# A change to a kernel

A Trainium2 kernel in raw Bass. Each change is traced through the code before it is run; then its result is given, and at the end why.

## The inputs

From the reference program:

~~~python
D_MODEL = 1024
BATCH = 1
SEQ = 256
DEPTH = 2
HEAD_DIM = 64
N_MEM = 256
MEM_HEADS = 4
CROSS_WIDTH = MEM_HEADS * HEAD_DIM
MIX_WIDTH = 12 * HEAD_DIM
ATTN_WIDTH = MIX_WIDTH + CROSS_WIDTH
EPS = 1e-6
NEG = -1e30
MLA_HEADS = 12
MLA_Q_RANK = 384
MLA_KV_RANK = 256
MLA_NOPE = 64
MLA_ROPE = 32
MLA_V = 64
MLA_QK = MLA_NOPE + MLA_ROPE
ROPE_THETA = 10000.0
Q_BLOCK = 128
MLA_IN = MLA_Q_RANK + MLA_KV_RANK + MLA_ROPE + CROSS_WIDTH
SWA_Q_HEADS = 12
SWA_KV_HEADS = 4
SWA_GROUP = SWA_Q_HEADS // SWA_KV_HEADS
WINDOW = 128
SWA_IN = (SWA_Q_HEADS + 2 * SWA_KV_HEADS) * HEAD_DIM + CROSS_WIDTH
D_FF = 4 * D_MODEL
N_MLA_LAYERS = (DEPTH + 1) // 2
N_SWA_LAYERS = DEPTH // 2
CHUNK = 64
CONV_WIDTH = D_MODEL // 2
LRU_WIDTH = D_MODEL // 2
CONV_GROUPS = CONV_WIDTH // HEAD_DIM
LRU_HEADS = LRU_WIDTH // HEAD_DIM
SHORT_CONV_K = 3
LRU_CONV_K = 4
RG_C = 8.0
SB_HEADS = D_MODEL // HEAD_DIM
D_FF_2 = ((8 * D_MODEL // 3 + 255) // 256) * 256
N_MOD = 6
def setup_inputs(seed=0):
    out = dict(first_inputs(seed))
    for name, value in second_inputs(seed + 1).items():
        if name != "x":
            out[name + "_2"] = value
    return out
def setup_inputs(seed=0):
    import zlib
    import numpy as np
    out = dict(_drawn_inputs(seed))
    spreads = {}
    factors = {'attn_norm_g': 6.198,
     'mem_norm_g': 8.0,
     'mla_q_norm_g': 8.0,
     'mla_kv_norm_g': 8.0,
     'swa_sinks': 14.894,
     'l0_mix_norm_2': 4.887,
     'l0_conv_b_b_2': 45.053,
     'l0_rg_a_b_2': 64.0,
     'l0_rg_x_b_2': 64.0,
     'l0_ffn_norm_2': 26.592,
     'l1_mix_norm_2': 149.292,
     'l1_q_norm_2': 200.0,
     'l1_k_norm_2': 200.0,
     'l1_ffn_norm_2': 37.253}
    for name, (base, spread) in spreads.items():
        noise = np.random.default_rng([zlib.crc32(name.encode()), seed]).standard_normal(out[name].shape)
        drawn = base * np.exp(spread * noise) if base else spread * noise
        out[name] = __import__('jax').numpy.asarray(drawn.astype(out[name].dtype))
    for name, factor in factors.items():
        out[name] = (out[name] * factor).astype(out[name].dtype)
    return out
~~~

## The kernel

This version passes the check below. Parts that the changes do not touch are left out, as marked.

~~~python
from contextlib import ExitStack
import math
import concourse.bass as bass
from concourse import mybir
F32 = mybir.dt.float32
F32R = mybir.dt.float32r
I32 = mybir.dt.int32
ALU = mybir.AluOpType
ACT = mybir.ActivationFunctionType
AX = mybir.AxisListType
P = 128
T = 256
NT = T // P
D = 1024
KD = D // P
# ... lines 16 to 19 left out
MLA_HEADS, QR, KVR, ROPE = 12, 384, 256, 32
# ... lines 21 to 25 left out
FF = 4 * D
GB = 256
SLOT = KD * BANK
# ... lines 29 to 41 left out
SHAPES = {"w_uq": (3, MLA_HEADS * QK), "w_ukv": (2, MLA_HEADS * 2 * HD), "swa": (KD, 384),
          "ffn_down0": (11, 256), "ffn_down1": (11, 256)}
SHAPE = [SHAPES.get(name, (KD, BANK)) for name, slots, _, _ in STREAM for _ in range(slots)]
SHAPE[FIRST_SLOT["w_in"] + 1] = (KD, QR + KVR + ROPE + CROSS - BANK)
# ... lines 46 to 52 left out
NORMS = [("mem", KD), ("attn0", KD), ("qn", 3), ("kvn", 2), ("mlp0", KD), ("attn1", KD), ("mlp1", KD),
         ("final", KD), ("mix0", KD), ("ffn0", KD), ("mix1", KD), ("ffn1", KD)]
MODULATED = {"mix0": (0, 0), "ffn0": (0, 1), "mix1": (1, 0), "ffn1": (1, 1)}
NORM_AT = {name: k for k, (name, _) in enumerate(NORMS)}
def squares(c):
    return 4 if c == KD else 1
def pieces(c):
    if c == KD:
        return [[0], [1], [2, 3], [4, 5], [6, 7]]
    return [list(range(a, min(a + 2, c))) for a in range(0, c, 2)]
NORM_SQ = [sum(squares(c) for name, c in NORMS[:k] if name != "mix0") for k in range(len(NORMS) + 1)]
SPLIT_NORMS = [c if name != "final" else 0 for name, c in NORMS]
NORM_PIECES = [sum(len(pieces(c)) for c in SPLIT_NORMS[:k]) for k in range(len(NORMS) + 1)]
ADA_GROUP = {"w_o0": 0, "up0": 1, "down0": 5, "swa": 9, "w_o1": 10, "up1": 11, "down1": 15, "gate_up0": 19}
HIDDEN_BEFORE = {"0": 0, "1": 16, "ffn0": 32, "ffn1": 43}
HEADS = [("mla", 0, h) for h in range(MLA_HEADS)] + [("cross", 0, h) for h in range(MEM_HEADS)] \
# ... lines 69 to 74 stand in the diff
    return hc % (MLA_HEADS + MEM_HEADS) % 3
def build(nc, a, out):
    ctx = ExitStack()
    with ctx:
        def sb(name, shape, dt=F32):
            return ctx.enter_context(nc.sbuf_tensor(name, shape, dt))
        def sem(name):
            return ctx.enter_context(nc.semaphore(name))
        raw = sb("raw", [P, 2, SLOT])
        w_hi = sb("w_hi", [P, 2, SLOT], F32R)
        w_lo = sb("w_lo", [P, 2, SLOT], F32R)
        ada_raw = sb("ada_raw", [P, 2, 2, BANK])
        xT = sb("xT", [P, KD, T])
        h_hi = sb("h_hi", [P, KD, T], F32R)
        gained_sq = nc.alloc_sbuf_tensor_at("gained_sq", [P, KD, T], F32, offset=nc.sbuf_base - 4 * KD * T)
        h_lo = sb("h_lo", [P, KD, T], F32R)
        h_full = nc.alloc_sbuf_tensor_at("h_full", [P, KD, T], F32, offset=nc.sbuf_base - 4 * KD * T)
# ... lines 92 to 99 left out
        modg = sb("modg", [P, 2, 2, KD])
# ... lines 101 to 110 left out
        silu_c = sb("silu_c", [P, KD])
# ... lines 112 to 116 left out
        def at(name, first, shape, dt=F32):
            return nc.alloc_sbuf_tensor_at(name, shape, dt, offset=arena_at + 4 * first)
        rows_mem = at("rows_mem", 3648, [P, NT, D])
        rows_x = at("rows_x", 5952, [P, NT, D])
        memT = at("memT", 8256, [P, KD, T])
        sq = at("sq", 10304, [P, KD, T])
# ... lines 123 to 139 left out
        sq_c = at("sq_c", 9792, [P, 3, T])
        cq_hi = at("cq_hi", 10560, [P, 3, T], F32R)
        cq_lo = at("cq_lo", 11328, [P, 3, T], F32R)
        ckv_hi = at("ckv_hi", 12096, [P, 2, T], F32R)
        ckv_lo = at("ckv_lo", 12608, [P, 2, T], F32R)
        cqT = at("cqT", 13120, [P, 3, T])
        ckvT = at("ckvT", 13888, [P, 2, T])
        rope_tmp = at("rope_tmp", 9792, [P, 4, NT, MLA_HEADS, HALF])
# ... lines 148 to 155 stand in the diff
        swa_v = at("swa_v", 2048, [P, NT, 4 * HD])
        qx1 = at("qx1", 2560, [P, 2, T])
        probs1 = at("probs1", 3072, [P, 3, BANK])
        probsT1 = at("probsT1", 8192, [P, 3, BANK])
        dist = at("dist", 4608, [P, 3 * P])
        alibi = at("alibi", 4992, [P, 2, 384])
        swa_kT_swapped = at("swa_kT_swapped", 12352, [P, 2, T])
        o_rows1 = at("o_rows1", 5760, [P, NT, D])
# ... lines 164 to 177 left out
        sb_qT = at("sb_qT", 6144, [P, KD, T])
        sb_kT = at("sb_kT", 8192, [P, KD, T])
# ... lines 180 to 186 left out
        ps = ctx.enter_context(nc.psum_tensor("ps", [P, 8, BANK], F32))
        NORM_BANK, ADA_BANK = 6, 7
        GAINED_BANK = 5
        SCORE_BANKS, TURNED_BANKS = (2, 3, 0), (4, 5, 1)
        vec_loaded, mem_loaded, x_loaded, pos_loaded = sem("vec_loaded"), sem("mem_loaded"), sem("x_loaded"), sem("pos_loaded")
        rg_loaded = sem("rg_loaded")
        raw_loaded = [sem("raw_loaded0"), sem("raw_loaded1")]
        split_hi, split_lo = sem("split_hi"), sem("split_lo")
# ... lines 195 to 200 stand in the diff
        vec_cols, resid_ready = sem("vec_cols"), sem("resid_ready")
        norm_sq, norm_sum, norm_total = sem("norm_sq"), sem("norm_sum"), sem("norm_total")
        gained = sem("gained")
        norm_var, norm_y, norm_h, norm_hi, norm_lo = (sem("norm_var"), sem("norm_y"), sem("norm_h"),
                                                      sem("norm_hi"), sem("norm_lo"))
        lam_log, decay_rates, gqk_ready, dist_ready = sem("lam_log"), sem("decay_rates"), sem("gqk_ready"), sem("dist_ready")
        angles, sines, rope_done = sem("angles"), sem("sines"), sem("rope_done")
        scores, biased, exped, probs_turned, probs_copied, heads_done, o_copied = (
            sem("scores"), sem("biased"), sem("exped"), sem("probs_turned"), sem("probs_copied"),
            sem("heads_done"), sem("o_copied"))
        alibi_ready, sink_arg, sink_exp = sem("alibi_ready"), sem("sink_arg"), sem("sink_exp")
        mix_turned, mix_full, mix_hi, mix_lo = sem("mix_turned"), sem("mix_full"), sem("mix_hi"), sem("mix_lo")
        hid_sq, hid_hi, hid_lo = sem("hid_sq"), sem("hid_hi"), sem("hid_lo")
        xr_ready, gates, gates_out, decay, tanh_done, gain_sq, gain = (
            sem("xr_ready"), sem("gates"), sem("gates_out"), sem("decay"), sem("tanh_done"), sem("gain_sq"), sem("gain"))
        qk_sq, qk_var, qk_y, qk_scaled, qk_turned, qk_out = (
            sem("qk_sq"), sem("qk_var"), sem("qk_y"), sem("qk_scaled"), sem("qk_turned"), sem("qk_out"))
        z_ready, z_soft, sp_ready, sp_masked, u_ready, sums_ready, logw_ready, w_exped, w_masked = (
            sem("z_ready"), sem("z_soft"), sem("sp_ready"), sem("sp_masked"), sem("u_ready"), sem("sums_ready"),
            sem("logw_ready"), sem("w_exped"), sem("w_masked"))
        q_out, k_out, qk_banks = sem("q_out"), sem("k_out"), sem("qk_banks")
        out_copied, stored = [sem("out_copied0"), sem("out_copied1")], sem("stored")
# ... lines 223 to 228 left out
        def ring(buf, slot, kc, cols):
            return buf[:, slot, 0:kc * cols].rearrange("p (c n) -> p c n", c=kc)
        class Slot:
            def __init__(self, phase, j, i=None, step=0):
                n = FIRST_SLOT[phase] + j
                grow = (lambda per, first: first) if i is None else (lambda per, first: i * (step * per) + first)
                self.slot = n % 2
                self.first = n < 2
                self.kc, self.cols = SHAPE[n]
                self.words = self.kc * self.cols
# ... lines 239 to 243 left out
        def turn(phase, j, i=None, step=0):
            return FIRST_TURN[phase] + j if i is None else i * step + (FIRST_TURN[phase] + j)
# ... lines 246 to 258 left out
        for key, name in (("rga_b", "l0_rg_a_b_2"), ("rgx_b", "l0_rg_x_b_2")):
            load_rows(rows_a, a[name].rearrange("(c two) j -> c (two j)", two=2), COL_A[key])
# ... lines 261 to 264 left out
        for key, name in (("gq", "l1_q_norm_2"), ("gk", "l1_k_norm_2")):
            for half in range(2):
                vector_loads.append((rows_b[COL_B[key]:COL_B[key] + 1, half * HD:(half + 1) * HD],
                                     a[name].rearrange("(o d) -> o d", o=1)))
        @block.sync
        def _(sp):
            def load(s, src):
                if not s.first:
                    sp.wait_ge(split_lo, s.free)
                kc = s.kc
                to, cut = ring(raw, s.slot, kc, s.cols), kc // 2
                sp.dma_start(to[:, 0:cut, :], src[:, 0:cut, :]).then_inc(raw_loaded[s.slot], 16)
                sp.dma_start(to[:, cut:kc, :], src[:, cut:kc, :]).then_inc(raw_loaded[s.slot], 16)
# ... lines 278 to 291 left out
            def load_columns(phase, w, slots, order=None):
                for j in range(slots):
                    at_block = order[j] if order else j
                    load(Slot(phase, j), k_major(w)[:, :, at_block * BANK:(at_block + 1) * BANK])
            def load_mlp(l):
# ... lines 297 to 300 left out
                with sp.Fori(0, 2) as i:
                    for j in range(4):
                        load(Slot(f"down{l}", j, i, 4), w_down[:, j * KD:(j + 1) * KD, bass.ds(i * BANK, BANK)])
            def load_ffn(l):
                gate, up, down = (k_major(a[f"l{l}_ffn_w_{x}_2"]) for x in ("gate", "up", "down"))
                def load_pair(s, first):
                    both = ring(raw, s.slot, KD, 2 * GB)
                    sp.wait_ge(split_lo, s.free)
                    sp.dma_start(both[:, :, 0:GB], gate[:, :, bass.ds(first, GB)]).then_inc(raw_loaded[s.slot], 16)
                    sp.dma_start(both[:, :, GB:2 * GB], up[:, :, bass.ds(first, GB)]).then_inc(raw_loaded[s.slot], 16)
# ... lines 311 to 314 left out
                with sp.Fori(0, 4) as i:
                    for j in range(2):
                        load(Slot(f"ffn_down{l}", j, i, 2), down[:, j * 11:(j + 1) * 11, bass.ds(i * 256, 256)])
            load_columns("w_o0", a["w_o"][0], 2)
# ... lines 319 to 321 left out
            load_columns("w_o1", a["w_o"][1], 2)
# ... lines 323 to 335 left out
        def _(pool):
# ... lines 337 to 349 left out
            for f in range(HALF):
                last = nc.gpsimd.memset(inv_freq[:, f:f + 1], float(10000.0 ** (-(f * 2.0) / ROPE)))
            last.then_inc(consts, 1)
            ada = [k_major(a[f"l{l}_ada_w_2"]) for l in range(2)]
            def ada_load(l, slot, group, quarter, m):
                if not (isinstance(m, int) and m < 2):
                    pool.wait_ge(ada_step, m * 2 - 2)
                pool.dma_start(ada_raw[:, slot, :, :], ada[l][:, 2 * quarter:2 * quarter + 2, group])\
                    .then_inc(ada_loaded[slot], 16)
            def ada_loads(first, last):
                cut = 12 * (first // 12)
                with pool.Fori(first, last) as g:
# ... lines 362 to 364 left out
            def ada_pair(group, half):
                for u in range(2):
                    at_group = slice(group % 12 * BANK, (group % 12 + 1) * BANK)
                    ada_load(group // 12, u, at_group, 2 * half + u, 4 * group + 2 * half + u)
# ... lines 369 to 383 left out
            pool.wait_ge(parts_done, parts_through(FIRST_SLOT["lru_in"] - 1))
            step(nc.gpsimd.memset(rg_w[:, :, :, :], 0.0), 8)
            for g, w in enumerate((a["l0_rg_a_w_2"], a["l0_rg_x_w_2"])):
                for half in range(2):
                    pool.dma_start(rg_w[half * HD:(half + 1) * HD, g, :, half * HD:(half + 1) * HD],
                                   w.rearrange("(b two) i j -> two i b j", two=2)[half]).then_inc(rg_loaded, 16)
            ada_loads(19, 23)
            ada_pair(23, 1)
            pool.wait_ge(parts_done, parts_through(FIRST_SLOT["qkv"] - 1))
# ... lines 393 to 399 left out
            mask = strict[:, :].unsqueeze(1).to_broadcast([P, 2, P])
# ... lines 401 to 415 left out
        def wait_pair(eng, name, q):
# ... lines 417 to 420 left out
            elif name == "mix1":
                for b in range(2):
                    eng.wait_ge(acc_out[b], turn("ffn_down0", q) + 1)
            elif name in ("qn", "kvn"):
                wait_source(eng, name)
            else:
                phase = {"mlp0": "w_o0", "attn1": "down0", "mlp1": "w_o1", "final": "down1", "ffn0": "lru_out",
                         "ffn1": "sb_out"}[name]
                eng.wait_ge(acc_out[q % 2], turn(phase, q // 2) + 1)
        def wait_source(eng, name):
# ... lines 431 to 434 left out
            else:
                last = {"qn": turn("w_in", 0), "kvn": turn("w_in", 1), "mlp0": turn("w_o0", 1), "attn1": turn("down0", 1),
                        "mlp1": turn("w_o1", 1), "final": turn("down1", 1), "ffn0": turn("lru_out", 1),
                        "mix1": turn("ffn_down0", 3), "ffn1": turn("sb_out", 1), "out": turn("ffn_down1", 3)}[name]
                eng.wait_ge(acc_out[0], last + 1)
                eng.wait_ge(acc_out[1], last + 1)
# ... lines 441 to 449 left out
        def _(act):
            steps = [0]
            def link(ins):
                steps[0] += 1
                ins.then_inc(act_step, 1)
                act.wait_ge(act_step, steps[0])
            def split(s, halves=(0, 1)):
                act.wait_ge(raw_loaded[s.slot], s.loaded)
                if not s.first:
                    act.wait_ge(parts_done, s.used)
                for half in halves:
                    cut = slice(half * s.words // 2, (half + 1) * s.words // 2)
                    nc.scalar.activation(w_hi[:, s.slot, cut], raw[:, s.slot, cut], ACT.Copy).then_inc(split_hi, 1)
            def norm(name, used=None, before_parts=None, meanwhile=None):
# ... lines 464 to 485 left out
                if used is not None:
                    before_parts()
                    act.wait_ge(parts_done, used)
# ... lines 489 to 499 left out
            def acc(b, cols=BANK):
                return ps[:, b, 0:cols]
            def wait_part(s, b):
                act.wait_ge(parts_done, wait_count(s, b))
# ... lines 504 to 525 left out
            nc.scalar.activation(silu_c[:, :], col_a[:, COL_A["c"]:COL_A["c"] + KD], ACT.Silu).then_inc(sines, 1)
# ... lines 527 to 535 left out
            for g in range(3):
                act.wait_ge(parts_done, Slot("w_uq", 0).before + 2 * g + 1)
# ... lines 538 to 541 left out
            for g in range(3):
                act.wait_ge(parts_done, Slot("w_ukv", 0).before + 2 * g + 1)
# ... lines 544 to 579 left out
            def heads(first, last):
                for hc in range(first, last + 1):
                    if hc < last:
# ... lines 583 to 596 left out
            def mlp(l):
                norm(f"mlp{l}")
                split(Slot(f"up{l}", 1))
                for j in range(8):
                    s = Slot(f"up{l}", j)
                    for b in range(2):
# ... lines 603 to 606 left out
                        act.wait_ge(acc_out[b], turn(f"up{l}", j) + 1)
                        nc.scalar.activation(full, full, ACT.Square).then_inc(hid_sq, 1)
                        act.wait_ge(hid_sq, 16 * l + 2 * j + b + 1)
                        nc.scalar.activation(a_hi[:, at_pair, :], full, ACT.Copy).then_inc(hid_hi, 1)
                    split(Slot(f"up{l}", j + 2))
                for j in range(7):
                    split(Slot(f"down{l}", j + 2))
# ... lines 614 to 616 left out
            for j in range(4):
                wait_part(Slot("swa", j), 0)
                two = acc(0).rearrange("p (c t) -> p c t", c=2)
                if j < 2:
                    nc.scalar.activation(swa_qT[:, 3 * j:3 * j + 2, :], two, ACT.Copy, scale=-HD ** -0.5).then_inc(acc_out[0], 1)
                elif j == 2:
                    nc.scalar.activation(swa_kT_swapped[0:HD, :, :], two[HD:P], ACT.Copy)
                    nc.scalar.activation(swa_kT_swapped[HD:P, :, :], two[0:HD], ACT.Copy)
                    nc.scalar.activation(swa_kT[:, :, :], two, ACT.Copy).then_inc(acc_out[0], 1)
                else:
                    nc.scalar.activation(qx1[:, :, :], two, ACT.Copy, scale=-HD ** -0.5).then_inc(acc_out[0], 1)
# ... lines 628 to 664 left out
            act.wait_ge(parts_done, parts_through(FIRST_SLOT["lru_in"] + 4))
            for n, q in enumerate(LRU_PAIRS):
                if q < 2:
                    act.wait_ge(acc_out[q], turn("lru_in", 4) + 1)
# ... lines 669 to 674 left out
            def ffn(l):
# ... lines 676 to 678 left out
                for j in range(11):
# ... lines 680 to 682 left out
                    act.wait_ge(acc_out[1], turn(f"gate_up{l}", j) + 1)
                    nc.scalar.activation(a_hi[:, at_pair, :], a_full[:, at_pair, :], ACT.Copy).then_inc(hid_hi, 1)
# ... lines 685 to 694 left out
            def qk_rows(j):
                part, half = j // 2, j % 2
                for b in range(2):
# ... lines 698 to 701 left out
                    nc.scalar.activation(sb_rows[:, part, b, half * BANK:(half + 1) * BANK], acc(b), ACT.Copy).then_inc(acc_out[b], 1)
                    if part < 2:
                        if j >= 1:
                            act.wait_ge(qk_var, j)
                        act.wait_ge(acc_out[b], turn("qkv", j) + 1)
                        nc.scalar.activation(sb_sq[:, b, :], sb_rows[:, part, b, half * BANK:(half + 1) * BANK], ACT.Square).then_inc(qk_sq, 1)
# ... lines 708 to 750 left out
        def _(dve):
            steps = [0]
            def link(ins):
                steps[0] += 1
                ins.then_inc(dve_step, 1)
                dve.wait_ge(dve_step, steps[0])
            def split(s, halves=(0, 1)):
                for half in halves:
                    cut = slice(half * s.words // 2, (half + 1) * s.words // 2)
                    dve.wait_ge(split_hi, s.split + (half + 1))
                    nc.vector.tensor_tensor(w_lo[:, s.slot, cut], raw[:, s.slot, cut], w_hi[:, s.slot, cut].bitcast(F32),
# ... lines 762 to 771 left out
            def norm(name, used=None, summed=False, before_low=None, meanwhile=None):
# ... lines 773 to 776 left out
                if c == KD:
# ... lines 778 to 791 left out
                if name in gains:
                    cols, key, first = gains[name]
                    gain_of = lambda ch: cols[:, COL_A[key] + first + ch:COL_A[key] + first + ch + 1]
# ... lines 795 to 808 left out
                for q, chunks in enumerate(pieces(c)):
# ... lines 810 to 812 left out
                    if used is not None and q == 1:
                        before_low()
                        dve.wait_ge(parts_done, used)
# ... lines 816 to 822 left out
            def final_and_mix0():
# ... lines 824 to 845 left out
                def low(q):
                    dve.wait_ge(norm_hi, NORM_PIECES[k2] + q + 1)
                    for ch in pieces(KD)[q]:
# ... lines 849 to 854 left out
                for q, chunks in enumerate(pieces(KD)):
# ... lines 856 to 863 left out
                low(len(pieces(KD)) - 1)
            def wait_part(s, b):
                dve.wait_ge(parts_done, wait_count(s, b))
            def two(bank):
                return ps[:, bank, :].rearrange("p (c t) -> p c t", c=2)
            def sum_before(following, j, b):
                if (j, b) == (1, 0) and following:
                    sum_squares(following)
            def add_to_residual(phase, j, following=None):
                for b in range(2):
# ... lines 874 to 880 stand in the diff
                    wait_part(Slot(phase, j), b)
                    for ch in range(2):
                        x = xT[:, 4 * j + 2 * b + ch, :]
                        g = 16 + 4 * j + 2 * b + ch
                        ins = nc.vector.scalar_tensor_tensor(x, ps[:, b, ch * T:(ch + 1) * T], mod[:, l, g:g + 1], x,
                                                             ALU.mult, ALU.add)
                    ins.then_inc(acc_out[b], 1)
                    sum_before(following, j, b)
            for q in range(4):
                dve.wait_ge(turned, 1 + q)
                nc.vector.tensor_copy(memT[:, 2 * q:2 * q + 2, :], two(2 + q)).then_inc(unturned, 1)
# ... lines 892 to 921 left out
            def mem_values(l, values):
                wait_part(Slot("mem", l), 1)
                nc.vector.tensor_copy(values[:, :, :], two(1)).then_inc(acc_out[1], 1)
# ... lines 925 to 941 left out
            for g in range(3):
                dve.wait_ge(parts_done, Slot("w_uq", 0).before + 2 * g + 2)
# ... lines 944 to 947 left out
            def rope(src, to, heads):
                c, sn = (x[:, :, :].unsqueeze(2).to_broadcast([P, NT, heads, HALF]) for x in (cosT, sinT))
# ... lines 950 to 956 left out
            for g in range(3):
                dve.wait_ge(parts_done, Slot("w_ukv", 0).before + 2 * g + 2)
# ... lines 959 to 961 left out
                if g == 0:
                    dve.wait_ge(sines, 3)
                    dve.wait_ge(acc_out[1], turn("w_uq", 2) + 1)
                    rope(krow[:, :, :].unsqueeze(2), krot[:, :, :].unsqueeze(2), 1)
                    dve.wait_ge(acc_out[0], turn("w_uq", 2) + 1)
                    rope(q_rows[:, :, :, HD:QK], q_rows[:, :, :, HD:QK], MLA_HEADS)
            nc.vector.tensor_copy(k_rows[:, :, :, HD:QK],
                                  krot[:, :, :].unsqueeze(2).to_broadcast([P, NT, MLA_HEADS, ROPE])).then_inc(rope_done, 1)
# ... lines 970 to 973 left out
            def bias_head(hc):
                kind, l, h = HEADS[hc]
                g, j, bank = hc // 4, hc % 4, SCORE_BANKS[lane(hc)]
# ... lines 977 to 979 left out
                if kind == "cross":
                    nc.vector.tensor_reduce(negmax[:, g, :, j], two(bank), AX.X, ALU.min).then_inc(biased, 1)
# ... lines 982 to 987 left out
                for t, cut in enumerate((slice(0, P), slice(P, 3 * P))):
                    ins = nc.vector.tensor_tensor_reduce(p[:, cut], ps[:, bank, cut], bias[:, cut], 1.0, start, ALU.add,
                                                         ALU.min, negmax[:, g, t, j:j + 1])
                ins.then_inc(biased, 1)
            def group_out(g, rows_to, first):
# ... lines 993 to 998 left out
                nc.vector.tensor_tensor(rows_to[:, :, first:first + 4 * HD].rearrange("p t (h d) -> p t h d", h=4),
                                        ps[:, 6 + g % 2, :].rearrange("p (t h d) -> p t h d", t=NT, h=4),
                                        rsum[:, :, :].unsqueeze(3).to_broadcast([P, NT, 4, HD]), ALU.mult).then_inc(o_copied, 1)
                dve.wait_ge(o_copied, g + 1)
            def heads(first, last, rows_to, begun=0):
                for hc in range(first, last + 2):
                    if hc < last:
# ... lines 1006 to 1009 left out
                        if hc % 4 == 3 and HEADS[hc][0] == "swa":
# ... lines 1011 to 1013 left out
                            nc.vector.tensor_tensor(sinkexp[:, :, :], negmax[:, g, :, :],
                                                    sink[:, h:h + 4].unsqueeze(1).to_broadcast([P, NT, 4]), ALU.add)\
# ... lines 1016 to 1024 left out
            def ada_unit(m, slot, quarter, loads):
                dve.wait_ge(ada_loaded[slot], loads)
                for q in range(2):
                    w, c = ada_raw[:, slot, q, :], silu_c[:, 2 * quarter + q:2 * quarter + q + 1]
# ... lines 1029 to 1034 left out
            def ada_units(phase, j, i=None):
                slot_no = 2 * ADA_GROUP[phase] + j
# ... lines 1037 to 1043 left out
            def ada_keep(first, last):
                ada_group_done(last)
                link(nc.vector.tensor_copy(ada_cols[:, 4 * first:4 * last], ps[:, ADA_BANK, 4 * first:4 * last]))
            def modulation(l):
                c = COL_B[f"ada_b{l}"]
                link(nc.vector.tensor_tensor(mod[:, l, :], ada_cols[:, 48 * l:48 * (l + 1)], col_b[:, c:c + 48], ALU.add))
                for q, key in enumerate((f"mix{l}", f"ffn{l}")):
                    ins = nc.vector.scalar_tensor_tensor(modg[:, l, q, :], mod[:, l, 8 + 24 * q:16 + 24 * q], 1.0,
                                                         col_a[:, COL_A[key]:COL_A[key] + KD], ALU.add, ALU.mult)
                link(ins)
            heads(0, 16, o_rows0)
            mix_low(0, [two(2 + q) for q in range(4)])
# ... lines 1056 to 1061 left out
            def mlp(l):
                ada_group_done(ADA_GROUP[f"w_o{l}"] + 1)
                norm(f"mlp{l}", summed=True)
                split(Slot(f"up{l}", 1))
                def hidden(i):
                    grow = (lambda per, first: first) if i is None else (lambda per, first: i * per + first)
                    for j in range(2):
                        for b in range(2):
                            at_pair = slice(4 * j + 2 * b, 4 * j + 2 * b + 2) if i is None else bass.ds(i * 8 + (4 * j + 2 * b), 2)
                            dve.wait_ge(hid_hi, grow(4, HIDDEN_BEFORE[str(l)] + 2 * j + b + 1))
                            nc.vector.tensor_tensor(a_lo[:, at_pair, :], a_full[:, at_pair, :],
                                                    a_hi[:, at_pair, :].bitcast(F32), ALU.subtract).then_inc(hid_lo, 1)
# ... lines 1074 to 1079 left out
                for j in range(8):
                    ada_units(f"down{l}", j)
                    if j % 4 == 3:
                        add_to_residual(f"down{l}", j // 4, following=("attn1", "final")[l])
                    if j < 7:
                        split(Slot(f"down{l}", j + 2))
                ada_group_done(ADA_GROUP[f"down{l}"] + 4)
# ... lines 1087 to 1109 left out
            mix_low(1, [two(2 + q) for q in range(4)])
# ... lines 1111 to 1121 left out
            def conv(to, src, taps, cols, key, bias=None, signal=None):
                for k in range(taps):
                    for c in range(4):
                        w = cols[:, key + 4 * k + c:key + 4 * k + c + 1]
# ... lines 1126 to 1135 left out
            for b in range(2):
                dve.wait_ge(acc_out[b], turn("lru_in", 0) + 1)
# ... lines 1138 to 1141 left out
            for b in range(2):
                wait_part(Slot("lru_in", 2), b)
                cut = slice(2 * b, 2 * b + 2)
                dve.wait_ge(acc_out[b], turn("lru_in", 1) + 1)
                nc.vector.tensor_tensor(conv_in[:, cut, 2:2 + T], gate_c[:, cut, :], two(b), ALU.mult).then_inc(acc_out[b], 1)
                dve.wait_ge(acc_out[b], turn("lru_in", 2) + 1)
# ... lines 1148 to 1161 left out
            dve.wait_ge(acc_out[0], turn("lru_in", 3) + 1)
            dve.wait_ge(acc_out[1], turn("lru_in", 3) + 1)
# ... lines 1164 to 1167 left out
            for q in range(2):
                wait_part(Slot("lru_in", 4), q)
                cut = slice(2 * q, 2 * q + 2)
                nc.vector.tensor_tensor(y_mix[:, cut, :], y_mix[:, cut, :], two(q), ALU.mult).then_inc(acc_out[q], 1)
# ... lines 1172 to 1176 left out
            def ffn(l):
                norm(f"ffn{l}", summed=True)
                split(Slot(f"gate_up{l}", 1))
                def hidden(j, i=None):
# ... lines 1181 to 1186 left out
                    dve.wait_ge(parts_done, s.before + 2)
                    dve.wait_ge(acc_out[0], grow(turn(f"gate_up{l}", j) + 1))
                    nc.vector.tensor_tensor(full, full, two(1), ALU.mult).then_inc(acc_out[1], 1)
                    dve.wait_ge(hid_hi, grow(HIDDEN_BEFORE[f"ffn{l}"] + j + 1))
                    nc.vector.tensor_tensor(a_lo[:, at_pair, :], full, a_hi[:, at_pair, :].bitcast(F32),
                                            ALU.subtract).then_inc(hid_lo, 1)
                    split(ahead)
                def add(i):
                    for b in range(2):
                        dve.wait_ge(parts_done, i * 4 + (Slot(f"ffn_down{l}", 1).before + b + 1))
                        if isinstance(i, int):
# ... lines 1198 to 1205 stand in the diff
                for j in (8, 9, 10):
                    hidden(j)
                if l == 0:
                    ada_keep(19, 24)
                    modulation(1)
                with dve.Fori(0, 3) as i:
                    split(Slot(f"ffn_down{l}", 2, i, 2))
# ... lines 1213 to 1221 left out
            for j in range(6):
                if j < 4:
                    part, half = j // 2, j % 2
# ... lines 1225 to 1235 left out
                    for b in range(2):
                        x = sb_rows[:, part, b, half * BANK:(half + 1) * BANK].rearrange("p (h d) -> p h d", h=8)
                        ins = nc.vector.tensor_tensor(x, x, sb_ms[:, 3, b, :].unsqueeze(2).to_broadcast([P, 8, HD]), ALU.mult)
# ... lines 1239 to 1259 left out
            mix_low(3, [two(2 + q) for q in range(4)])
# ... lines 1261 to 1269 left out
        def _(pe):
            def product(to, sh, sl, mh, ml, first, last):
                nc.tensor.matmul(to, sh, mh, start=first, stop=False, skip_group_check=True)
                nc.tensor.matmul(to, sh, ml, start=False, stop=False, skip_group_check=True)
                return nc.tensor.matmul(to, sl, mh, start=False, stop=last, skip_group_check=True)
            def features(s, b, blocks, hi, lo, first=True, last=True, chunk=0):
                wh, wl = ring(w_hi, s.slot, s.kc, s.cols), ring(w_lo, s.slot, s.kc, s.cols)
                for q, block_of in enumerate(blocks):
                    for c in range(s.kc):
# ... lines 1279 to 1284 stand in the diff
                cut = slice(t * P, (t + 1) * P)
                for c in range(s.kc):
                    ins = product(to, hi[:, c, cut], lo[:, c, cut], wh[:, c, col:col + n], wl[:, c, col:col + n],
                                  first and c == 0, last and c == s.kc - 1)
                return ins
            def at_col(col):
                return lambda w, c: w[:, c, col:col + P]
            def wait_acc(b, t):
                pe.wait_ge(acc_out[b], t)
            def norm_sum_all(name):
                k = NORM_AT[name]
                pe.wait_ge(norm_sum, k + 1)
                wide = NORMS[k][1] == KD
                ins = nc.tensor.matmul(ps[:, NORM_BANK, 0:T], ones[:, :], scratch[:, 0, :], start=True, stop=not wide)
                if wide:
                    pe.wait_ge(norm_sq, NORM_SQ[k + 1])
                    for ch in (KD - 2, KD - 1):
                        ins = nc.tensor.matmul(ps[:, NORM_BANK, 0:T], ones[:, :], norm_io(name)[1][:, ch, :], start=False,
                                               stop=ch == KD - 1)
# ... lines 1304 to 1306 left out
            def ada_reduce(group):
                pe.wait_ge(ada_step, group * 8 + 8)
                for q in range(4):
                    col = group * 4 + q
                    to = ps[:, ADA_BANK, col:col + 1] if isinstance(group, int) else ps[:, ADA_BANK, bass.ds(col, 1)]
# ... lines 1312 to 1314 left out
            def two_bank_slot(phase, j, i=None, step=0, reduce=None):
                s = Slot(phase, j, i, step)
                pe.wait_ge(split_lo, s.split + 2)
                for b in range(2):
                    if b and reduce is not None:
                        ada_reduce(reduce)
                    wait_acc(b, turn(phase, j, i, step))
                    features(s, b, [at_col((2 * b + q) * P) for q in range(2)], h_hi, h_lo).then_inc(parts_done, 1)
            def four_blocks(phase, slots, first=0):
                for j in range(first, slots):
                    two_bank_slot(phase, j)
            def as_chunks_arrive(phase, name, work=None, order=range(4)):
                s = Slot(phase, 0)
                wh, wl = ring(w_hi, s.slot, s.kc, s.cols), ring(w_lo, s.slot, s.kc, s.cols)
                if isinstance(name, int):
                    low_part, before, arriving = mix_lo, 4 * name, [[2 * q, 2 * q + 1] for q in order]
                else:
                    low_part, before, arriving = norm_lo, NORM_PIECES[NORM_AT[name]], pieces(KD)
                if work is None:
                    work = [("features", (2 * b * P, (2 * b + 1) * P)) for b in range(2)]
                regions = []
                for b, (kind, *what) in enumerate(work):
                    if kind == "features":
                        regions.append([(ps[:, b, q * T:(q + 1) * T],
                                         lambda c, col=col: (wh[:, c, col:col + P], wl[:, c, col:col + P], h_hi[:, c, :], h_lo[:, c, :]))
                                        for q, col in enumerate(what[0])])
                    else:
                        col, n, tiles = what
                        regions.append([(ps[:, b, to:to + n],
                                         lambda c, t=t: (h_hi[:, c, t * P:(t + 1) * P], h_lo[:, c, t * P:(t + 1) * P],
                                                         wh[:, c, col:col + n], wl[:, c, col:col + n]))
                                        for t, to in tiles])
                pe.wait_ge(split_lo, s.split + 2)
                for b in range(2):
                    if turn(phase, 0):
                        wait_acc(b, turn(phase, 0))
                for p, chunks in enumerate(arriving):
                    pe.wait_ge(low_part, before + p + 1)
                    for b in range(2):
# ... lines 1354 to 1357 left out
                        if chunks is arriving[-1]:
                            ins.then_inc(parts_done, 1)
            def turn_pair(bank, src, ncols=P):
                for ch in range(2):
                    for t in range(NT):
                        ins = nc.tensor.transpose(ps[0:ncols, bank, ch * T + t * P:ch * T + (t + 1) * P], src(ch, t), ident[:, :])
# ... lines 1364 to 1376 left out
            as_chunks_arrive("mem", "mem", [("features", (0, P)), ("rows", CROSS, CROSS, [(0, 0), (1, T)])])
# ... lines 1378 to 1380 left out
            features(s, 0, [at_col(0), at_col(P)], h_hi, h_lo).then_inc(parts_done, 1)
            norm_sum_all("attn0")
            wait_acc(1, 1)
            token_rows(s, ps[:, 1, 0:T], 0, CROSS, CROSS, h_hi, h_lo, last=False)
            token_rows(s, ps[:, 1, T:2 * T], 1, CROSS, CROSS, h_hi, h_lo, first=False).then_inc(parts_done, 1)
            as_chunks_arrive("w_in", "attn0")
            s, t = Slot("w_in", 1), turn("w_in", 1)
            pe.wait_ge(split_lo, s.split + 2)
            wait_acc(0, t)
            features(s, 0, [at_col(0), at_col(P + ROPE)], h_hi, h_lo).then_inc(parts_done, 1)
            norm_sum_all("qn")
            wait_acc(1, t)
            features(s, 1, [at_col(2 * P + ROPE)], h_hi, h_lo, last=False)
            for tile in range(NT):
                ins = token_rows(s, ps[:, 1, T + tile * ROPE:T + (tile + 1) * ROPE], tile, P, ROPE, h_hi, h_lo,
                                 first=False, last=tile == 1)
            ins.then_inc(parts_done, 1)
            norm_sum_all("kvn")
            for phase, name, hi, lo, n in (("w_uq", "qn", cq_hi, cq_lo, 4 * QK), ("w_ukv", "kvn", ckv_hi, ckv_lo, 8 * HD)):
                s = Slot(phase, 0)
                wait_norm(name)
                pe.wait_ge(split_lo, s.split + 2)
                for g in range(3):
                    for tile in range(NT):
                        wait_acc(tile, turn(phase, g))
                        token_rows(s, ps[:, tile, 0:n], tile, g * n, n, hi, lo).then_inc(parts_done, 1)
            pe.wait_ge(rope_done, 1)
            pe.wait_ge(resid_ready, 4)
            for c in range(2):
                pe.wait_ge(acc_out[c], turn("w_ukv", 2) + 1)
# ... lines 1411 to 1417 left out
            def score_head(hc):
# ... lines 1419 to 1422 left out
                if kind == "cross":
                    rows_of = slice(h % 2 * HD, (h % 2 + 1) * HD)
                    q, k = (qx0 if l == 0 else qx1)[rows_of, h // 2, :], (mem_k0 if l == 0 else mem_k1)[rows_of, h // 2, :]
                    nc.tensor.matmul(s[:, 0:T], q[:, 0:P], k, start=True, stop=False, skip_group_check=True)
                    nc.tensor.matmul(s[:, T:2 * T], q[:, P:T], k, start=False, stop=True, skip_group_check=True).then_inc(scores, 1)
# ... lines 1428 to 1435 left out
                nc.tensor.matmul(s[:, 0:P], q[:, 0:P], k[:, 0:P], start=True, stop=False, skip_group_check=True)
                nc.tensor.matmul(s[:, P:3 * P], q[:, P:T], k, start=False, stop=True, skip_group_check=True).then_inc(scores, 1)
# ... lines 1438 to 1448 left out
            def values_head(hc):
# ... lines 1450 to 1456 left out
                for n, (qt, kt) in enumerate(blocks):
# ... lines 1458 to 1463 left out
                    ins = nc.tensor.matmul(ps[:, 6 + g % 2, qt * T + j * HD:qt * T + (j + 1) * HD], p[:, n * P:(n + 1) * P], v,
                                           start=j == 0 and n == 0, stop=j == 3 and n == len(blocks) - 1, skip_group_check=True)
                ins.then_inc(heads_done, 1)
            def heads(first, last, begun=0, values_ready=None):
                for hc in range(first + begun, first + 2):
                    score_head(hc)
                for hc in range(first, last + 1):
                    if hc + 2 < last:
# ... lines 1472 to 1474 left out
                    if hc < last:
# ... lines 1476 to 1489 left out
            def mlp(l):
                norm_sum_all(f"mlp{l}")
                as_chunks_arrive(f"up{l}", f"mlp{l}")
                two_bank_slot(f"up{l}", 1)
                with pe.Fori(1, 4) as i:
                    two_bank_slot(f"up{l}", 0, i, 2, reduce=i + (ADA_GROUP[f"up{l}"] - 1))
                    two_bank_slot(f"up{l}", 1, i, 2)
                for i in range(2):
                    for j in range(4):
                        s = Slot(f"down{l}", 4 * i + j)
# ... lines 1500 to 1511 stand in the diff
            as_chunks_arrive("swa", "attn1", [("features", (0, P)), ("features", (2 * P,))])
            for j in range(1, 4):
                s, t = Slot("swa", j), turn("swa", j)
                pe.wait_ge(split_lo, s.split + 2)
                wait_acc(0, t)
                blocks = [at_col(0), at_col(P)] if j < 3 else [at_col(P), at_col(2 * P)]
                features(s, 0, blocks, h_hi, h_lo).then_inc(parts_done, 1)
# ... lines 1519 to 1525 left out
                if j < 2:
                    features(s, 1, [at_col(2 * P)], h_hi, h_lo).then_inc(parts_done, 1)
                else:
                    col = 2 * P if j == 2 else 0
                    token_rows(s, ps[:, 1, 0:P], 0, col, P, h_hi, h_lo, last=False)
                    token_rows(s, ps[:, 1, P:2 * P], 1, col, P, h_hi, h_lo, first=False).then_inc(parts_done, 1)
            pe.wait_ge(kept_columns, 1)
            pe.wait_ge(acc_out[0], turn("swa", 3) + 1)
            heads(16, 32, begun=2, values_ready=turn("swa", 3) + 1)
# ... lines 1535 to 1542 left out
            for ch in (0, KD - 2, KD - 1):
                ins = nc.tensor.matmul(ps[:, GAINED_BANK, 0:T], ones[:, :], gained_sq[:, ch, :], start=ch == 0, stop=ch == KD - 1)
# ... lines 1545 to 1549 left out
            for g in range(2):
                for c in range(4):
                    ins = nc.tensor.matmul(ps[:, 2 + 2 * g + c // 2, c % 2 * T:(c % 2 + 1) * T], rg_w[:, g, c, :], xr[:, c, :],
                                           start=c % 2 == 0, stop=c % 2 == 1, skip_group_check=True)
# ... lines 1554 to 1558 left out
            def ffn(l):
# ... lines 1560 to 1563 left out
                    two_bank_slot(f"gate_up{l}", 0, i, 2, reduce=i + 18 if l == 0 else None)
                    two_bank_slot(f"gate_up{l}", 1, i, 2)
                two_bank_slot(f"gate_up{l}", 10, reduce=23 if l == 0 else None)
                def down(i):
                    for j in range(2):
                        s = Slot(f"ffn_down{l}", j, i, 2)
                        pe.wait_ge(hid_lo, HIDDEN_BEFORE[f"ffn{l}"] + (6 if j == 0 else 11))
                        pe.wait_ge(split_lo, s.split + 2)
# ... lines 1572 to 1578 stand in the diff
            norm_sum_all("mix1")
            def turn_qk(j):
                pe.wait_ge(qk_scaled, j + 1)
                for q in range(2):
                    if j >= 2:
                        pe.wait_ge(qk_out, 2 * (j - 2) + q + 1)
                    turn_pair(2 + 2 * (j % 2) + q, lambda ch, t: sb_rows[:, j // 2, t, (4 * (j % 2) + 2 * q + ch) * P:
                                                                         (4 * (j % 2) + 2 * q + ch + 1) * P]).then_inc(qk_turned, 1)
            def z_head(h):
# ... lines 1588 to 1591 left out
                nc.tensor.matmul(z[:, 0:T], sb_kT[rows_of, c, 0:P], sb_qT[rows_of, c, :], start=True, stop=False,
                                 skip_group_check=True)
                nc.tensor.matmul(z[:, T:T + P], sb_kT[rows_of, c, P:T], sb_qT[rows_of, c, P:T], start=False, stop=True,
                                 skip_group_check=True).then_inc(z_ready, 1)
            as_chunks_arrive("qkv", "mix1", [("rows", 0, BANK, [(b, 0)]) for b in range(2)])
            for j in range(1, 6):
                s, t = Slot("qkv", j), turn("qkv", j)
                pe.wait_ge(split_lo, s.split + 2)
                for b in range(2):
# ... lines 1601 to 1605 left out
                    token_rows(s, ps[:, b, :], b, 0, BANK, h_hi, h_lo).then_inc(parts_done, 1)
                if 1 <= j < 5:
                    turn_qk(j - 1)
            pe.wait_ge(acc_out[0], turn("qkv", 5) + 1)
            pe.wait_ge(pool_step, 12)
            def sum_head(h):
# ... lines 1612 to 1615 left out
                nc.tensor.matmul(to[:, 0:384], suffix[:, :], sp_of, start=True, stop=False, skip_group_check=True)
                nc.tensor.matmul(to[:, P:T], ones[:, :], sp_of[:, T:T + P], start=False, stop=True,
                                 skip_group_check=True).then_inc(sums_ready, 1)
            def sb_values(h):
# ... lines 1620 to 1623 left out
                for n, (qt, kt) in enumerate(((0, 0), (1, 0), (1, 1))):
                    ins = nc.tensor.matmul(ps[:, 6 + g % 2, qt * T + j * HD:qt * T + (j + 1) * HD],
                                           sb_u[:, h % 4, n * P:(n + 1) * P], sb_rows[:, 2, kt, h * HD:(h + 1) * HD],
                                           start=j == 0 and n == 0, stop=j == 3 and n == 2, skip_group_check=True)
                ins.then_inc(heads_done, 1)
            for h in range(SB_HEADS + 2):
                if h == 2:
                    pe.wait_ge(acc_out[1], turn("qkv", 5) + 1)
# ... lines 1632 to 1663 left out
~~~

## The check

Each version is built for the chip and then run in the instruction-level simulator with its race detector on. The run must end, and the outputs must be finite and agree with the reference within bounds. A version can fail by a data race, a semaphore race, a deadlock, NaN or inf, wrong values, a read of memory that it has not written, or a refusal by the build. The simulator fills memory that was never written with NaN and refuses most reads of bytes that still belong to an earlier tile.

## Change 1, to the kernel above

~~~diff
--- before.py
+++ after.py
@@ -69,6 +69,7 @@
     + [("swa", 1, h) for h in range(SWA_HEADS)] + [("cross", 1, h) for h in range(MEM_HEADS)]
 SPLIT_AFTER = (3, 6)
 SB_HEADS = 16
+DOWN_BANKS = ((0, 2), (4, 2))
 LRU_ORDER = (4, 1, 2, 3, 0)
 LRU_PAIRS = (2, 3, 0, 1)
 def lane(hc):
@@ -148,8 +149,8 @@
         inv_freq = at("inv_freq", 15936, [P, HALF])
         angle = at("angle", 15952, [P, 5, NT * HALF])
         o_rows0 = at("o_rows0", 5952, [P, NT, D])
-        a_hi = at("a_hi", 0, [P, FF // P, T], F32R)
-        a_lo = at("a_lo", 8192, [P, FF // P, T], F32R)
+        a_both = at("a_both", 0, [P, 2, FF // P, T], F32R)
+        a_hi, a_lo = a_both[:, 0, :, :], a_both[:, 1, :, :]
         a_full = at("a_full", 8192, [P, FF // P, T])
         swa_qT = at("swa_qT", 0, [P, 6, T])
         swa_kT = at("swa_kT", 1536, [P, 2, T])
@@ -195,6 +196,7 @@
         parts_done = sem("parts_done")
         acc_out = [sem("acc_out0"), sem("acc_out1")]
         ada_loaded = [sem("ada_loaded0"), sem("ada_loaded1")]
+        half_added = sem("half_added")
         ada_step, ada_reduced, kept_columns = sem("ada_step"), sem("ada_reduced"), sem("kept_columns")
         consts, dve_step, act_step, pool_step = sem("consts"), sem("dve_step"), sem("act_step"), sem("pool_step")
         turned, unturned = sem("turned"), sem("unturned")
@@ -874,7 +876,12 @@
                     s = Slot(phase, j if phase.startswith("w_o") else 4 * j + 3)
                     wait_part(s, b)
                     x = xT[:, 4 * j + 2 * b:4 * j + 2 * b + 2, :]
-                    nc.vector.tensor_tensor(x, x, two(b), ALU.add).then_inc(acc_out[b], 1)
+                    if phase.startswith("w_o"):
+                        nc.vector.tensor_tensor(x, x, two(b), ALU.add).then_inc(acc_out[b], 1)
+                    else:
+                        first = DOWN_BANKS[j][b]
+                        link(nc.vector.tensor_tensor(x, x, ps[:, first:first + 2, 0:T], ALU.add))
+                        nc.vector.tensor_tensor(x, x, ps[:, first:first + 2, T:2 * T], ALU.add).then_inc(acc_out[b], 1)
                     sum_before(following, j, b)
             def add_gated(phase, j, l, following=None):
                 for b in range(2):
@@ -1198,8 +1205,14 @@
                             x, g = xT[:, 2 * i + b, :], mod[:, l, 40 + 2 * i + b:41 + 2 * i + b]
                         else:
                             x, g = xT[:, bass.ds(i * 2 + b, 1), :], mod[:, l, bass.ds(i * 2 + (40 + b), 1)]
-                        y = ps[:, b, 0:T] if isinstance(i, int) else ps[:, b, 0:T].unsqueeze(1)
-                        nc.vector.scalar_tensor_tensor(x, y, g, x, ALU.mult, ALU.add).then_inc(acc_out[b], 1)
+                        for half in range(2):
+                            y = ps[:, b, half * T:(half + 1) * T]
+                            y = y if isinstance(i, int) else y.unsqueeze(1)
+                            ins = nc.vector.scalar_tensor_tensor(x, y, g, x, ALU.mult, ALU.add)
+                            if half == 0:
+                                ins.then_inc(half_added, 1)
+                                dve.wait_ge(half_added, i * 2 + (8 * l + b + 1))
+                        ins.then_inc(acc_out[b], 1)
                 with dve.Fori(0, 4) as i:
                     for j in range(2):
                         hidden(j, i)
@@ -1279,6 +1292,14 @@
                         ins = product(ps[:, b, q * T:(q + 1) * T], block_of(wh, c), block_of(wl, c),
                                       hi[:, chunk + c, :], lo[:, chunk + c, :],
                                       first and q == 0 and c == 0, last and q == len(blocks) - 1 and c == s.kc - 1)
+                return ins
+            def block_beside(s, bank, block_of, first, last, chunk):
+                wh, wl = ring(w_hi, s.slot, s.kc, s.cols), ring(w_lo, s.slot, s.kc, s.cols)
+                for c in range(s.kc):
+                    nc.tensor.matmul(ps[:, bank, :].rearrange("p (two t) -> p two t", two=2), block_of(wh, c),
+                                     a_both[:, :, chunk + c, :], start=first and c == 0, stop=False, skip_group_check=True)
+                    ins = nc.tensor.matmul(ps[:, bank, 0:T], block_of(wl, c), a_hi[:, chunk + c, :], start=False,
+                                           stop=last and c == s.kc - 1, skip_group_check=True)
                 return ins
             def token_rows(s, to, t, col, n, hi, lo, first=True, last=True):
                 wh, wl = ring(w_hi, s.slot, s.kc, s.cols), ring(w_lo, s.slot, s.kc, s.cols)
@@ -1500,12 +1521,13 @@
                         pe.wait_ge(hid_lo, HIDDEN_BEFORE[str(l)] + 4 * (j + 1))
                         pe.wait_ge(split_lo, s.split + 2)
                         for b in range(2):
-                            if j == 0:
-                                wait_acc(b, turn(f"down{l}", i))
+                            if j == 0 and (i, b) != (1, 0):
+                                wait_acc(1, turn(f"down{l}", i))
                             if b == 1 and j % 2 == 0:
                                 ada_reduce(ADA_GROUP[f"down{l}"] + 2 * i + j // 2 - 1)
-                            features(s, b, [at_col((2 * b + q) * P) for q in range(2)], a_hi, a_lo, first=j == 0, last=j == 3,
-                                     chunk=KD * j).then_inc(parts_done, 1)
+                            for q in range(2):
+                                ins = block_beside(s, DOWN_BANKS[i][b] + q, at_col((2 * b + q) * P), j == 0, j == 3, KD * j)
+                            ins.then_inc(parts_done, 1)
                 ada_reduce(ADA_GROUP[f"down{l}"] + 3)
             mlp(0)
             norm_sum_all("attn1")
@@ -1572,7 +1594,7 @@
                         for b in range(2):
                             if j == 0:
                                 wait_acc(b, i + turn(f"ffn_down{l}", 0))
-                            features(s, b, [at_col(b * P)], a_hi, a_lo, first=j == 0, last=j == 1, chunk=11 * j).then_inc(parts_done, 1)
+                            block_beside(s, b, at_col(b * P), j == 0, j == 1, 11 * j).then_inc(parts_done, 1)
                 with pe.Fori(0, 4) as i:
                     down(i)
             ffn(0)
~~~

### Trace

1. The diff, hunk by hunk.
 - `DOWN_BANKS = ((0, 2), (4, 2))` names the first PSUM bank for turn i, part b.
 - `a_both` [P, 2, 32, 256] F32R at word 0 replaces the tensors `a_hi` and `a_lo`, which become views of it.
 - A new semaphore `half_added`.
 - `add_to_residual`: the down phases add two PSUM halves over two banks, with a `link` between.
 - ffn `add(i)`: two `scalar_tensor_tensor` per part, with `half_added` between.
 - PE: new `block_beside`, one 512-column matmul plus one 256-column matmul per chunk.
 - PE mlp down: banks from `DOWN_BANKS`, and different `wait_acc` conditions.
 - PE ffn down: `block_beside` into bank b.

2. Layout. `a_both` holds 2*32*256 = 16384 words. View 0 starts at word 0 and view 1 at word 8192, exactly the old starts. `a_full` at 8192 still aliases the low part. `a_hi[:, at_pair, :]` with `bass.ds` now indexes a view. The same form is applied to the rearranged view `gate[:, :, bass.ds(first, GB)]`, so indexing a view dynamically is established.

3. Arithmetic of `block_beside`. The moving operand `a_both[:, :, chunk + c, :]` is [P, 2, 256], 512 columns, with a step of 8192 elements between halves. That fits a 16-bit step. The output is one full bank seen as [P, 2, 256], which fits the one-bank limit. Columns 0:256 collect wh*hi and wl*hi; columns 256:512 collect wh*lo. Their sum is the three products of `product`. Stationary and moving are both F32R.

4. Are accumulation bits right? The first chunk has `start=True` on the whole bank, so both halves are overwritten and their bits set. The second matmul has `start=False` and adds to 0:256. For mlp down, start is only at j == 0, c == 0, and each q has its own bank, so no group clears another. The Trainium skill's PSUM page says the stop flag has no effect on hardware, and `features` also left its q = 0 region without one. In ffn down, j = 0 covers chunks 0..10 and j = 1 covers 11..21, with starts as before.

5. Are both parts written before the PE reads them? At down slot j the PE waits `hid_lo` for 4*(j+1) pairs, which is chunks 0..8j+7. Slot j reads 8j..8j+7. DVE's low subtraction follows `hid_hi`, so the hi part is also complete. Ffn waits 6 pairs (12 chunks, 11 needed), then 11 pairs (22).

6. The changed waits, i = 0. For b = 0 the PE waits only `acc_out[1] >= turn(down, 0)` and then overwrites banks 0 and 1. Could ACT still be reading bank 0 of up slot 7? ACT runs b = 0 and then b = 1, and executes `act.wait_ge(acc_out[b], turn(f"up{l}", j) + 1)` for b = 0 before its b = 1 work. The b = 1 release therefore implies that the bank 0 release has landed. This covers bank 0 and bank 1 together. The left-out lines 603 to 606 hold the release itself; the printed wait after it fixes the order.

7. Banks 2 and 3, at (0, 1). Their earlier users are the heads and the turned mix, read for `mix_low` through `two(2 + q)`. The w_o product waits each `mix_lo` count, and mlp follows w_o and its norm. Bank 6 serves the norm and bank 7 the ada columns, so neither is among 2..5. No printed line uses 2..5 inside mlp.

8. Turn i = 1. (1, 0) writes banks 4 and 5 with no wait. Turn 0 used 0..3, and the last users of 4 and 5 are the mix turns already closed. Meanwhile DVE may read 0..3: different banks, no collision. (1, 1) writes 2 and 3 after `acc_out[1] >= turn(down, 1)`. That increment rides on DVE's second add of turn 0, b = 1. Its first add, which reads the same banks, was completed by `link` before the second was issued. Both readers are covered.

9. Can (1, 1) hang? DVE's add for turn 0 sits at its j = 3, after parts of slot 3. The split of slot 4 comes at DVE's j = 2. The PE can thus finish slot 3, and start slot 4's b = 0, without needing the add. The ada reduction still follows the wait as before, and its operands come from units issued earlier. No cycle appears.

10. DVE residual add. Turn 0: b = 0 reads banks 0:2, b = 1 reads 2:4. Turn 1: 4:6, then 2:4. Bank `first + q` holds output block 2b + q, and x is chunks 4j + 2b and the next, so the [P, 2, 256] shapes and order agree. Each instruction has one PSUM tensor input and writes SBUF. The second add reads x written by the first; `link` raises `dve_step` and waits for it. The caller is a Python loop, so its static count is sound. `wait_part` for slot 4j + 3 comes on `parts_done` after both q banks, as `ins.then_inc` follows the q loop: one increment per b, as before.

11. Later reuse. Swa slot 0 waits both `acc_out` counts for banks 0 and 1. Heads 16 and 17 score in banks 2 and 3, after swa work that needs `attn1`, hence all down adds. After mlp 1, bank 5 receives the gained sums. `gained_sq` carries squares of the finished x, including chunks 4 and 5, which DVE produced by reading banks 4 and 5. The lines forming index 0 are left out; the last two indices are chunks 6 and 7, added after those reads.

12. Ffn add counts. The threshold is i*2 + 8l + b + 1. For l = 0: i = 0 gives 1, 2; i = 1 gives 3, 4; i = 3 gives 7, 8. For l = 1: 9 to 16. One increment precedes each wait, so no other increment can meet it. y and x are [P, 1, 256] for register i and [P, 256] for an integer. Gate g multiplies each half, so (y0 + y1)*g + x results. `acc_out[b]` rides on the last read, and the PE's next turn waits it before overwriting the full bank.

13. Increments on `acc_out[0]`: ACT's for up 7 precedes the PE's down work through step 6, and DVE's next follows the PE's parts. Order is kept despite the dropped wait on index 0.

14. Weighing. The riskiest new access is the PE's write to bank 0 at down turn 0 while waiting only on `acc_out[1]`; ACT's wait on `acc_out[0]` before its b = 1 work closes it. The second risk, banks 2 and 3 at (1, 1), is closed by the release on the second add after `link`. The forecast is that the version passes.

Verdict before the run: it passes the check (chance of passing: 87 in 100).

### Result

The version passed the check. It also gave the right result on a Trainium2 chip.

## Why change 1 passed

A near version failed with a data race:

~~~text
PsumBankConflict: PSUM bank conflict (core 0): Activation READ(ps) and the earlier PE WRITE(ps) both use PSUM bank 1, partitions 0-31, and nothing orders them: the earlier instruction is PE instruction #1738 and engine Activation is only synchronized with PE instructions through #1719.
Prior Instruction I-6335 :  PE Matmult out=[dt.float32@ps_set+512:[[4096, 128], [1, 512]]] in=[dt.float32r@a_both_83_set+256:[[16384, 128], [8192, 2], [1, 256]], dt.float32r@w_hi_set+640:[[8192, 128], [1, 128]]] start_tensor_calc=False stop_tensor_calc=False tile_size=(128, 128) tile_position=(0, 0) 
[cut]
~~~

From that version to this one:

~~~diff
--- before.py
+++ after.py
@@ -1522,6 +1522,6 @@
                         pe.wait_ge(split_lo, s.split + 2)
                         for b in range(2):
-                            if j == 0 and (i == 0 or b == 1):
-                                wait_acc(b, turn(f"down{l}", i))
+                            if j == 0 and (i, b) != (1, 0):
+                                wait_acc(1, turn(f"down{l}", i))
                             if b == 1 and j % 2 == 0:
                                 ada_reduce(ADA_GROUP[f"down{l}"] + 2 * i + j // 2 - 1)
~~~

The weakest place is the first down turn. `block_beside` now gives part b = 0 two whole banks, `DOWN_BANKS[0][0] + q`, so banks 0 and 1. The up phase used these as its b = 0 and b = 1 banks. `wait_acc(1, turn(f"down{l}", i))` keeps it right. ACT handles b = 0 and then b = 1, and `act.wait_ge(acc_out[b], turn(f"up{l}", j) + 1)` for b = 0 stands before its b = 1 work. The release on `acc_out[1]` therefore implies the one on `acc_out[0]`.

The near version used `wait_acc(b, ...)`, so part b = 0 waited for bank 0's release only. Its message shows the PE write `ps_set+512` (bank 1), with `a_both_83_set+256` and `w_hi_set+640`. That is chunk 1, column 128: q = 1 of part b = 0 in the first down slot. The Activation read of bank 1 that collides with it is likely the last up slot's b = 1 evacuation. Nothing ordered the two.

The rule comes from the message and agrees with the Trainium skill's PSUM page: two engines on one bank and quadrant must be ordered. The wait, or an earlier one of the PE, must cover every bank written. The (1, 0) and (1, 1) cases behave alike in both versions.

The trace in hindsight. The forecast was right. Step 6 decided it: one wait on `acc_out[1]` covers banks 0 and 1, and the near version's message shows the conflict that this wait prevents. Step 11 rests partly on left-out lines: for bank 5 it leans on chunks 6 and 7, but the loop `for ch in (0, KD - 2, KD - 1)` writes the bank with index 0 first, and the code that protects that write is not printed. Step 7 also leans on left-out waits for banks 2 to 5. The pass settles both doubts for this program, as well as step 9's question about a hang. Recounted and correct: `half_added` targets 1 to 8 and 9 to 16, `hid_lo` 4*(j+1) pairs, and the 8192-element step.

To carry over. When a matmul group is widened or moved to other PSUM banks, list every bank that each part now writes and check that its wait, or an earlier one, implies the release by the previous reader of each one; a semaphore index that used to match the bank number may no longer do so.
